# A change to a kernel

A Trainium2 kernel in Tile. Each change is traced through the code before it is run; then its result is given, and at the end why.

## The inputs

From the reference program:

~~~python
D_MODEL = 1024
BATCH = 1
SEQ = 1024
DEPTH = 1
DEC_BATCH = 8
DEC_SEQ = 16
PAST_LEN = 1024
CHUNK = 64
Q_BLOCK = 128
HG_HEADS = 4
HG_DK = 128
HG_DV = 128
MLA_HEADS = 4
MLA_NOPE = 128
MLA_ROPE = 64
MLA_V = 128
Q_LORA = 384
KV_LORA = 256
ROPE_THETA = 10000.0
MLA_SCALE = (MLA_NOPE + MLA_ROPE) ** -0.5
MIX_WIDTH = HG_HEADS * HG_DV + MLA_HEADS * MLA_V
IN_WIDTH = 2 * HG_HEADS * HG_DK + 2 * HG_HEADS * HG_DV + Q_LORA + KV_LORA + MLA_ROPE
D_FF = 2816
CONV_W = 3
EPS = 1e-6
kernel_name = 'hymba_hgrn2_mla_convglu_adaln_stream_step'
_drawn_inputs = setup_inputs
def setup_inputs(seed: int = 0) -> dict:
    key = jax.random.key(seed)
    ks = jax.random.split(key, 26)
    D = D_MODEL
    L = DEPTH
    def nrm(k, shape, scale):
        return jax.random.normal(k, shape, jnp.float32) * scale
    return {
        'x_prompt': nrm(ks[0], (BATCH, SEQ, D), 1.0),
        'x_sample': nrm(ks[1], (DEC_BATCH, DEC_SEQ, D), 1.0),
        'c_prompt': nrm(ks[2], (BATCH, D), 1.0),
        'c_sample': nrm(ks[3], (DEC_BATCH, D), 1.0),
        'cache_kv_latent': nrm(ks[4], (L, DEC_BATCH, PAST_LEN, KV_LORA), 1.0),
        'cache_k_rope': nrm(ks[5], (L, DEC_BATCH, PAST_LEN, MLA_ROPE), 1.0),
        'state_hgrn': nrm(ks[6], (L, DEC_BATCH, HG_HEADS, HG_DK, HG_DV), 0.5),
        'state_ffn_conv': nrm(ks[7], (L, DEC_BATCH, CONV_W - 1, D_FF), 1.0),
        'w_ada': nrm(ks[8], (L, D, 6 * D), 0.5 * D ** -0.5),
        'b_ada': nrm(ks[9], (L, 6 * D), 0.01),
        'norm_mix_gain': 1.0 + nrm(ks[10], (L, D), 0.02),
        'w_in': nrm(ks[11], (L, D, IN_WIDTH), D ** -0.5),
        'hg_lb_logits': nrm(ks[12], (L + 1, HG_HEADS * HG_DK), 0.1),
        'hg_norm_gain': 1.0 + nrm(ks[13], (L, HG_DV), 0.02),
        'mla_q_norm_gain': 1.0 + nrm(ks[14], (L, Q_LORA), 0.02),
        'mla_kv_norm_gain': 1.0 + nrm(ks[15], (L, KV_LORA), 0.02),
        'w_uq': nrm(ks[16], (L, Q_LORA, MLA_HEADS * (MLA_NOPE + MLA_ROPE)), Q_LORA ** -0.5),
        'w_uk': nrm(ks[17], (L, KV_LORA, MLA_HEADS, MLA_NOPE), KV_LORA ** -0.5),
        'w_uv': nrm(ks[18], (L, KV_LORA, MLA_HEADS, MLA_V), KV_LORA ** -0.5),
        'w_out': nrm(ks[19], (L, MIX_WIDTH, D), MIX_WIDTH ** -0.5),
        'norm_ffn_gain': 1.0 + nrm(ks[20], (L, D), 0.02),
        'w_up': nrm(ks[21], (L, D, 2 * D_FF), D ** -0.5),
        'conv_w': nrm(ks[22], (L, CONV_W, D_FF), CONV_W ** -0.5),
        'conv_b': nrm(ks[23], (L, D_FF), 0.01),
        'w_down': nrm(ks[24], (L, D_FF, D), D_FF ** -0.5),
        'final_norm_gain': 1.0 + nrm(ks[25], (D,), 0.02),
    }
def setup_inputs(seed=0):
    import zlib
    import numpy as np
    out = dict(_drawn_inputs(seed))
    spreads = {}
    factors = {'cache_kv_latent': 5.074,
     'cache_k_rope': 8.0,
     'norm_mix_gain': 2.996,
     'hg_norm_gain': 8.0,
     'mla_q_norm_gain': 8.0,
     'mla_kv_norm_gain': 3.011,
     'w_uq': 2.827,
     'w_uk': 3.138,
     'norm_ffn_gain': 8.876,
     'conv_b': 37.322,
     'final_norm_gain': 7.757}
    for name, (base, spread) in spreads.items():
        noise = np.random.default_rng([zlib.crc32(name.encode()), seed]).standard_normal(out[name].shape)
        drawn = base * np.exp(spread * noise) if base else spread * noise
        out[name] = __import__('jax').numpy.asarray(drawn.astype(out[name].dtype))
    for name, factor in factors.items():
        out[name] = (out[name] * factor).astype(out[name].dtype)
    return out
~~~

## The kernel

This version passes the check below. Parts that the changes do not touch are left out, as marked.

~~~python
import math
from contextlib import ExitStack
from itertools import chain
import numpy as np
import concourse.bacc as bacc
import concourse.bass as bass
import concourse.tile as tile
from concourse import mybir
from concourse.bass_utils import run_bass_kernel_spmd
F32 = mybir.dt.float32
F32R = mybir.dt.float32r
U8 = mybir.dt.uint8
AF = mybir.ActivationFunctionType
ALU = mybir.AluOpType
AX = mybir.AxisListType
P = 128
DM = 1024
SEQ = 1024
NB = 8
DS = 16
NSMP = NB * DS
T = SEQ + NSMP
PAST = 1024
HH = 4
QL = 384
KVL = 256
ROPE = 64
DFF = 2816
NFF = DFF // P
EPS = 1e-6
SCALE = (128 + 64) ** -0.5
HSCALE = 128 ** -0.5
KT = DM // P
TG = 384
NTG = 3
NT = T // P
HALF = T // 4
EXT = 2 + SEQ + NB * (DS + 2)
CV = EXT - 2
NEG = -3.0e38
SH1, SC1, G1, SH2, SC2, G2 = range(6)
ADA_BLOCKS = (
    [((SC1, i), (SH1, i)) for i in range(8)]
    + [((G1, 2 * i), (G1, 2 * i + 1)) for i in range(4)]
    + [((SC2, i), (SH2, i)) for i in range(8)]
    + [((G2, 2 * i), (G2, 2 * i + 1)) for i in range(4)]
)
V_BADA = 0
V_GMIX = 48
V_GFFN = 56
V_GFIN = 64
V_QG = 72
V_KVG = 75
V_HGG = 77
V_LB = 78
V_CW = 86
V_CB = 152
NV = 174
FB11, FB22, FB21, FT1, FT2, FT3, FT4 = range(7)
LEVELS = (0, 1, 2, 4, 8, 16)
def _masks():
    m = np.zeros((P, len(LEVELS), 32), np.float32)
    s = np.arange(P) % 32
    t = np.arange(32)
    for i, h in enumerate(LEVELS):
        if h == 0:
            ok = s[:, None] == t[None, :]
        else:
            ok = (
                (s[:, None] // (2 * h) == t[None, :] // (2 * h))
                & ((s[:, None] // h) % 2 == 0)
                & ((t[None, :] // h) % 2 == 1)
            )
        m[:, i] = ok
    return m
def _rope_tables():
    half = ROPE // 2
    inv = (10000.0 ** (-np.arange(half) / half)).astype(np.float32)
    pos = np.concatenate([np.arange(SEQ), np.tile(PAST + np.arange(DS), NB)]).astype(np.float32)
    ang = (pos[None, :] * inv[:, None]).astype(np.float32)
    cos = np.cos(ang.astype(np.float64)).astype(np.float32)
    sin = np.sin(ang.astype(np.float64)).astype(np.float32)
    return np.tile(cos, (4, 1)), np.concatenate([-sin, sin, -sin, sin], 0)
# ... lines 84 to 98 left out
    def unit(a):
        return a.reshape(a.shape[0] // P, P, a.shape[1]).transpose(1, 0, 2)
    def cols(a, o, n=P):
        return unit(a[:, o:o + n])
# ... lines 103 to 128 left out
    def ch(a):
        return a.reshape(-1, P).T
# ... lines 131 to 146 left out
OUTS = {
# ... lines 148 to 172 left out
class Layer:
    def __init__(self, tc, I, O, ctx):
        self.tc, self.nc, self.I, self.O = tc, tc.nc, I, O
        e = ctx.enter_context
        self.cp = e(tc.tile_pool(name="cp", bufs=1))
        self.pp = e(tc.tile_pool(name="pp", bufs=1, space=bass.MemoryType.PSUM))
        self.dp = e(tc.tile_pool(name="dp", bufs=1, space=bass.MemoryType.DRAM))
        self.wp = e(tc.tile_pool(name="wp", bufs=1))
        self.up = e(tc.tile_pool(name="up", bufs=1))
        self.n = 0
        self.slabs = {}
        self.bg, self.slow = [], []
    def name(self, s):
        self.n += 1
        return f"{s}{self.n}"
    def u(self, shape=(P, T), dt=F32, s="u"):
        return self.up.tile(list(shape), dt, tag="u", bufs=24, name=self.name(s))
    def b(self, shape=(P, T), dt=F32, s="b"):
        return self.up.tile(list(shape), dt, tag="b", bufs=12, name=self.name(s))
    def s(self, shape, dt=F32):
        return self.up.tile(list(shape), dt, tag="s", bufs=6, name=self.name("s"))
    def t(self, n=1, k="t"):
        return self.up.tile([P, n], F32, tag="t", bufs=12, name=self.name(k))
    def ps(self, tag="mm"):
        return self.pp.tile([P, 512], F32, tag=tag, bufs=4, name=self.name(tag))
    def w(self, shape, dt=F32):
        return self.wp.tile(list(shape), dt, tag="w", bufs=7, name=self.name("w"))
    def slab(self, kind, i, dt):
        if (kind, i, dt) not in self.slabs:
            self.slabs.pop((kind, i, F32 if dt == F32R else F32R), None)
            n = self.name(kind)
            if kind == "W":
                t = self.wp.tile([P, DM], dt, tag="w", bufs=7, name=n)
            else:
                t = self.up.tile([P, T if kind == "U" else EXT], dt, tag=kind.lower(), bufs=24 if kind == "U" else 12, name=n)
            self.slabs[kind, i, dt] = t
        return self.slabs[kind, i, dt]
    def U(self, i, n=T):
        return self.slab("U", i, F32R)[:, :n]
    def B(self, i, n=T, dt=F32):
        return self.slab("B", i, dt)[:, :n]
    def W(self, i, dt=F32R, n=DM):
        return self.slab("W", i, dt)[:, :n]
    def const(self, shape, dt=F32):
        return self.cp.tile(list(shape), dt, name=self.name("c"))
    def step(self, n):
        for _ in range(n):
            self.advance(self.bg)
        for _ in range(2):
            self.advance(self.slow)
    def advance(self, gens):
        for g in list(gens):
            if next(g, self) is self:
                gens.remove(g)
    def drain(self, gens=None):
        while gens or (gens is None and self.bg):
            self.advance(gens or self.bg)
    def wload(self, src, shape, eng=None, new=None):
        nc = self.nc
        w = new or self.w
        raw, hi, lo = w(shape), w(shape, F32R), w(shape, F32R)
# ... lines 234 to 242 left out
        return hi, lo
    def split(self, hi, lo, raw):
        self.nc.scalar.copy(hi, raw)
        self.nc.vector.tensor_sub(lo, raw, hi.bitcast(F32))
    def mm3(self, out, w, x, start, stop):
        mm = self.nc.tensor.matmul
        mm(out, lhsT=w[0], rhs=x[0], start=start, stop=False)
        mm(out, lhsT=w[0], rhs=x[1], start=False, stop=False)
        mm(out, lhsT=w[1], rhs=x[0], start=False, stop=stop)
    def rstd(self, r, v, l):
        nc = self.nc
        nc.scalar.activation(l, v, AF.Ln)
        nc.scalar.activation(r, l, AF.Exp, scale=-0.5)
        nc.vector.tensor_mul(l, r, r)
        nc.vector.scalar_tensor_tensor(l, v, -0.5, l, op0=ALU.mult, op1=ALU.mult)
        nc.vector.scalar_tensor_tensor(r, l, 1.5, r, op0=ALU.add, op1=ALU.mult)
    def ms(self, v, sq, n, tag="bg"):
        nc = self.nc
        w = sq.shape[-1]
        for o in range(0, w, 512):
            m = min(512, w - o)
            p = self.ps(tag)
            nc.tensor.matmul(p[:, :m], lhsT=self.ones, rhs=sq[:, o:o + m], start=True, stop=True)
            nc.vector.tensor_scalar(v[:, o:o + m], p[:, :m], 1.0 / n, EPS, op0=ALU.mult, op1=ALU.add)
    def explog(self):
        self.tc.keep_in_program_order(self.nc.scalar.preload_act_table_set("natural_log_exp_and_others"))
    def constants(self):
        nc, I = self.nc, self.I
        self.vec = self.const([P, NV])
        cst = self.const([P, 2 * P + 24])
        self.ident, self.ones = cst[:, :P], cst[:, P:2 * P]
        self.sel, self.of4, self.of2 = cst[:, 2 * P:2 * P + 18], cst[:, 2 * P + 18:2 * P + 22], cst[:, 2 * P + 22:]
        self.msk = self.const([P, len(LEVELS), 32], U8)
        self.mod = self.const([P, 6, KT, 9])
# ... lines 277 to 284 left out
        self.xs = [self.b(s="x") for _ in range(KT)]
# ... lines 286 to 290 left out
    def prepare(self):
        nc, I = self.nc, self.I
# ... lines 293 to 300 left out
        V = self.vec
# ... lines 302 to 316 left out
    def masks(self):
        mf = self.s([P, len(LEVELS), 32])
        self.nc.sync.dma_start(mf, self.I["msk"])
        self.nc.vector.tensor_copy(self.msk, mf)
    def ada_load(self, b, new=None):
        w = [(new or self.u)([P, 4, 256], s="wa") for _ in range(2)]
        for i in range(2):
            self.nc.sync.dma_start(w[i], self.I["w_ada"][b, :, 4 * i:4 * i + 4])
        return w
    def ada_mm(self, part, sc, w, first, last):
        for half in range(2):
            for j in range(4):
                self.nc.tensor.matmul(
                    part[32 * j:32 * j + 32, :256], lhsT=sc[:, 4 * half + j], rhs=w[half][:, j],
                    start=first and half == 0, stop=last and half == 1, tile_position=(0, 32 * j),
                )
    def ada_out(self, part, bs):
        nc = self.nc
        n = len(bs)
# ... lines 336 to 338 left out
        res = self.ps("bg")
# ... lines 340 to 352 left out
    def ada(self, b, w):
        part = self.ps("bg")
        self.ada_mm(part, self.sc[0], w, True, True)
        yield from self.ada_out(part, (b,))
    def ada_rest(self):
        for b in range(8, 24, 2):
            part = None
            for i in range(2):
                w = self.ada_load(b + i, self.b)
                yield
                part = part or self.ps("bg")
                self.ada_mm(part, self.sc[i], w, i == 0, i == 1)
            yield from self.ada_out(part, (b, b + 1))
    def smod(self, m, i):
        return self.mod[:, m, i, 1:9].unsqueeze(2).to_broadcast([P, NB, DS])
    def modulate(self, t, kt, sc, sh, lo, hi):
        nc = self.nc
        n = min(hi, SEQ) - lo
        if n > 0:
            nc.scalar.activation(t[:, :n], t[:, :n], AF.Identity, bias=self.mod[:, sh, kt, 0:1], scale=self.mod[:, sc, kt, 0:1])
        if hi > SEQ:
            v = t[:, n:].rearrange("p (b t) -> p b t", t=DS)
            nc.vector.tensor_mul(v, v, self.smod(sc, kt))
            nc.vector.tensor_add(v, v, self.smod(sh, kt))
    def front(self):
        nc, I = self.nc, self.I
        cs = [slice(TG * g, TG * g + TG) for g in range(NTG)]
        xs = self.xs
        h = self.h = [(self.u(dt=F32R, s="hh"), self.u(dt=F32R, s="hl")) for _ in range(KT)]
        r = {}
        def load(g):
            for kt in range(KT):
                nc.sync.dma_start(xs[kt][:, cs[g]], I["x"][kt, :, cs[g]])
        def weight(src, shape, new):
            raw, hi, lo = [f(shape, t) for f, t in zip(new, (F32, F32R, F32R))]
            nc.sync.dma_start(raw, src)
            def convert(eng, between=None):
                nc.scalar.copy(hi, raw)
                if between:
                    between()
                eng.tensor_sub(lo, raw, hi.bitcast(F32))
            return (hi, lo), convert
        def stats(g):
            c = cs[g]
            p = self.ps("bg")
# ... lines 398 to 416 left out
        def prep(kt, g):
            lo, hi = TG * g, min(TG * g + TG, SEQ)
            x, sc, sh = xs[kt], self.mod[:, SC1, kt, 0:1], self.mod[:, SH1, kt, 0:1]
            c = slice(lo, hi)
            nc.vector.scalar_tensor_tensor(x[:, c], x[:, c], sc, r[g][:, :hi - lo], op0=ALU.mult, op1=ALU.mult)
            nc.scalar.activation(h[kt][0][:, c], x[:, c], AF.Identity, bias=sh)
            nc.vector.scalar_tensor_tensor(h[kt][1][:, c], x[:, c], sh, h[kt][0][:, c].bitcast(F32), op0=ALU.add, op1=ALU.subtract)
            if hi < TG * g + TG:
                c = slice(SEQ, T)
                nc.vector.tensor_mul(x[:, c], x[:, c], r[g][:, hi - lo:])
                self.modulate(x[:, c], kt, SC1, SH1, SEQ, T)
                self.split(h[kt][0][:, c], h[kt][1][:, c], x[:, c])
        w, u = self.w, self.u
        W, wa = [], []
        banks = []
        def mult_u(i, kt, g, bank=None):
            w, b = W[i][0], bank or banks[i]
            self.mm3(b[:, :TG], (w[0][:, kt], w[1][:, kt]), (h[kt][0][:, cs[g]], h[kt][1][:, cs[g]]), kt == 0, kt == KT - 1)
        def mult_v(kt, j, bank):
            c = slice(P * j, P * j + P)
            w = W[3 + kt // 4][0]
            self.mm3(bank[:, :256], (h[kt][0][:, c], h[kt][1][:, c]), (w[0][:, kt % 4], w[1][:, kt % 4]), kt == 0, kt == KT - 1)
        def unit_w(j):
            W.append(weight(I["w_in"][j], [P, KT, P], (w, w, w)))
        def half_w(i, new):
            W.append(weight(I["w_hi"][0, :, 4 * i:4 * i + 4], [P, 4, 256], new))
# ... lines 443 to 458 left out
            banks += [self.ps("mm") for _ in range(4)] + [self.ps("bg") for _ in range(2)]
# ... lines 460 to 471 left out
                def us():
                    for i in range(2 if kt < 1 else 3):
                        for k in range(0 if i == 2 and kt == 1 else kt, kt + 1):
                            mult_u(i, k, 0)
                def vs_(n):
                    for k in range(0 if n == 2 else n, n + 1):
                        for j in range(3):
                            mult_v(k, j, banks[3 + j])
# ... lines 480 to 496 left out
        def out_u(i, g, bank):
            if i == 2:
                nc.scalar.mul(outs[i][:, cs[g]], bank[:, :TG], HSCALE)
            else:
                nc.scalar.copy(outs[i][:, cs[g]], bank[:, :TG])
        def out_v(j, bank):
            for i in range(2):
                nc.scalar.copy(vs[i][:, j], bank[:, P * i:P * i + P])
# ... lines 505 to 509 left out
            b = [self.ps("mm") for _ in range(3)]
# ... lines 511 to 523 left out
                p = self.ps("mm")
# ... lines 525 to 528 left out
    def fill(self):
        while self.queue and len(self.ahead) < 2:
            self.ahead.append(self.wload(*self.queue.pop(0)))
    def next_weight(self):
        self.fill()
        w = self.ahead.pop(0)
        self.fill()
        return w
    def unit(self, j, scale=None, steps=4, new=None):
        nc = self.nc
        w = self.next_weight()
# ... lines 540 to 551 left out
        return o
    def vpair(self, pr, steps=3):
        nc = self.nc
        ws = [self.next_weight() for _ in range(2)]
# ... lines 556 to 568 left out
    def hgrn(self, hd, hf, hg, hq, v):
        nc, I = self.nc, self.I
# ... lines 571 to 585 left out
        A = self.s([P, NT, 32])
        AF_ = self.b([P, NT, P], s="AF")
        nc.gpsimd.memset(AF_, 0.0)
        for li, h in enumerate(LEVELS + (32,)):
# ... lines 590 to 592 left out
            else:
                X = self.b(s="X")
                def vw(a, i):
                    return a[:, :ns].rearrange("p (n two h) -> p n two h", two=2, h=h)[:, :, i]
# ... lines 597 to 612 left out
            pb = self.ps("bg")
# ... lines 614 to 635 left out
        X = self.b([P, 8, 2, 64], s="X")
        def half(a, i):
            return a[:, :SEQ].rearrange("p (j c t) -> p j c t", c=2, t=64)[:, :, i]
# ... lines 639 to 649 left out
        pb = self.ps("bg")
# ... lines 651 to 661 left out
            pb = self.ps("bg")
# ... lines 663 to 666 left out
        S = self.b([P, 8, P], s="S")
        for o in range(0, 8, 4):
            pb = self.ps("bg")
# ... lines 670 to 683 left out
        pu = [self.ps("bg") for _ in range(2)]
# ... lines 685 to 691 left out
        pb = self.ps("bg")
# ... lines 693 to 699 left out
        ot, sq = self.b(s="ot"), self.b(s="sq")
# ... lines 701 to 703 left out
            pb = self.ps("bg")
# ... lines 705 to 720 left out
            p = self.ps("bg")[:, :TG]
# ... lines 722 to 729 left out
    def phase_b(self):
        self.mix = [self.dp.tile([P, T], F32, name=self.name("mix")) for _ in range(8)]
# ... lines 732 to 749 left out
        acc, sq = self.b(s="acc"), self.b(s="sq")
# ... lines 751 to 778 left out
    def latent_q(self, cq):
        yield from self.normed(cq, V_QG, QL)
        for t in cq:
            hi, lo = self.u(dt=F32R, s="cqh"), self.u(dt=F32R, s="cql")
            self.split(hi, lo, t)
            self.cqs.append((hi, lo))
            yield
    def latent_kv(self, lat):
        nc = self.nc
        yield from self.normed(lat, V_KVG, KVL)
        for j, t in enumerate(lat):
            nc.scalar.dma_start(self.O["lat_o"][j], t)
            hi, lo = self.b([P, SEQ], F32R, s="lh"), self.b([P, SEQ], F32R, s="ll")
            self.split(hi, lo, t[:, :SEQ])
            nc.gpsimd.tensor_copy(self.lat_s[:, j], t[:, SEQ:])
            self.lats.append((hi, lo))
            yield
    def rope_k(self, kp):
        nc = self.nc
        yield from self.rope(kp, self.b)
        nc.scalar.dma_start(self.O["kpe_o"], kp[:ROPE])
        self.kph, self.kpl = self.b([P, SEQ], F32R, s="kh"), self.b([P, SEQ], F32R, s="kl")
        self.split(self.kph, self.kpl, kp[:, :SEQ])
        nc.scalar.copy(self.kp_s, kp[:, SEQ:])
        yield
# ... lines 804 to 821 left out
        nc, I, V = self.nc, self.I, self.vec
# ... lines 823 to 832 left out
        lat.append(self.unit(15, steps=2, new=self.b))
        lat.append(self.unit(16, steps=2, new=self.b))
# ... lines 835 to 842 left out
        order = (4, 0, 1, 2, 3, 5)
# ... lines 844 to 886 left out
    def keys(self, pr):
        nc = self.nc
        K = []
# ... lines 890 to 901 left out
        V = []
# ... lines 903 to 917 left out
        for p, _ in pieces:
# ... lines 919 to 936 left out
        nc, mm = self.nc, self.nc.tensor.matmul
# ... lines 938 to 966 left out
            pb = self.ps("bg")
# ... lines 968 to 981 left out
        po = self.ps("bg")
# ... lines 983 to 994 left out
    def sample_mla(self):
        nc, I, mm = self.nc, self.I, self.nc.tensor.matmul
# ... lines 997 to 1000 left out
            p = self.ps("bg")
# ... lines 1002 to 1006 left out
        p = self.ps("bg")
# ... lines 1008 to 1010 left out
        for pr in range(NB // 2):
# ... lines 1012 to 1041 left out
            pb = self.ps("bg")
# ... lines 1043 to 1046 left out
                ps.append(self.ps("bg"))
# ... lines 1048 to 1068 left out
            PT = self.u([P, NT, P], s="PT")
            for o in range(0, NT, 4):
                m = min(4, NT - o)
                pb = self.ps("bg")
# ... lines 1073 to 1077 left out
            po = self.ps("bg")
# ... lines 1079 to 1085 left out
            pb = self.ps("bg")
# ... lines 1087 to 1094 left out
        pb = self.ps("bg")
# ... lines 1096 to 1103 left out
    def phase_c(self):
# ... lines 1105 to 1107 left out
        for pr in range(2):
            K, V = self.keys(pr)
# ... lines 1110 to 1123 left out
        self.values(soft[0], soft[1], self.weights_t(soft[1], soft[2]), soft[3])
    def sumsq(self, acc, x, first, eng=None):
        nc = self.nc
        eng = eng or nc.gpsimd
        if first:
            nc.scalar.activation(acc, x, AF.Square)
        else:
            sq = self.s([P, TG])
            nc.scalar.activation(sq, x, AF.Square)
            eng.tensor_add(acc, acc, sq)
    def out_weights(self):
        nc = self.nc
        while self.queue and not self.ahead:
            i = self.n_out % 2
            self.n_out += 1
            raw, hi, lo = [a.rearrange("p (k n) -> p k n", n=P) for a in (self.W(5 + i, F32), self.W(2 * i), self.W(2 * i + 1))]
            nc.sync.dma_start(raw, self.I["w_out"][self.queue.pop(0)])
            with self.tc.high_priority():
                nc.scalar.copy(hi, raw)
                nc.vector.tensor_sub(lo[:, :7], raw[:, :7], hi[:, :7].bitcast(F32))
                nc.gpsimd.tensor_sub(lo[:, 7:], raw[:, 7:], hi[:, 7:].bitcast(F32))
            self.ahead.append((hi, lo))
    def mixed(self, hf, ms):
        nc = self.nc
        n = 2 * HALF
        for k in range(0, KT, 2):
            raw, hi, lo = self.u([P, 2, n], s="mr"), self.u([P, 2, n], F32R, s="mh"), self.u([P, 2, n], F32R, s="ml")
            for i in range(2):
                nc.sync.dma_start(raw[:, i], self.mix[k + i][:, n * hf:n * hf + n])
            self.split(hi, lo, raw)
            ms += [(hi[:, i], lo[:, i]) for i in range(2)]
            yield
    def x2_slab(self, hf, k):
        if hf == 1 and k > 1:
            if k not in self.x2_more:
                self.x2_more[k] = self.u([P, 2, 2 * HALF], s="x2")
            return self.x2_more[k]
        return self.B((4, 6)[hf] + k).rearrange("p (two n) -> p two n", two=2)
    def proj_out(self, hf, ms, steps):
        nc = self.nc
        n = 2 * HALF
        base = n * hf
        st = self.B((10, 8)[hf]).rearrange("p (two n) -> p two n", two=2)
        acc, sq = st[:, 0], st[:, 1]
        self.x2_more, kept = {}, self.kept
        order = ((0, 1, 2, 3, 4, 5, 6, 7), (6, 7, 0, 1, 2, 3, 4, 5))[hf]
        for i, d in enumerate(order):
            x2 = self.x2_slab(hf, d % 4)[:, d // 4]
            nc.sync.dma_start(x2, self.I["x"][d, :, base:base + n])
            if hf and i < 2:
                w = kept[i]
            else:
                w = self.ahead.pop(0)
            if i < KT - 1 if hf == 0 else i:
                self.out_weights()
            self.kept = self.kept[-1:] + [w]
            for c in (slice(0, HALF), slice(HALF, n)):
                p = self.ps()
                for k in range(KT):
                    self.mm3(p[:, :HALF], (w[0][:, k], w[1][:, k]), [a[:, c] for a in ms[k]], k == 0, k == KT - 1)
                self.residual(x2[:, c], p, d, base + c.start, G1)
                self.step(steps)
            nc.scalar.dma_start(self.x2d[d][:, base:base + n], x2)
            nc.scalar.activation(sq if i else acc, x2, AF.Square)
            if i:
                nc.vector.tensor_add(acc, acc, sq)
        return acc
    def form_slabs(self, hf):
        if hf == 0:
            s = [self.U(i) for i in range(14)]
        else:
            s = [self.U(i) for i in range(14, 20)] + [self.B(i, T, F32R) for i in range(4, 8)] + [self.U(i) for i in range(20, 24)]
        s = [a.rearrange("p (k n) -> p k n", n=HALF) for a in s]
        order = (FB11, FB21, FB22, FT1, FT2, FT4, FT3)
        return {f: (s[2 * i], s[2 * i + 1]) for i, f in enumerate(order)}
    def norm2(self, hf, acc, forms):
        nc = self.nc
        n = 2 * HALF
        base = n * hf
        rv = self.B((11, 3)[hf]).rearrange("p (two n) -> p two n", two=2)
        r, v = rv[:, 0], rv[:, 1]
        for i in range(2):
            c = slice(HALF * i, HALF * i + HALF)
            p = self.ps("bg")[:, :HALF]
            nc.tensor.matmul(p, lhsT=self.ones, rhs=acc[:, c], start=True, stop=True)
            nc.vector.tensor_scalar(v[:, c], p, 1.0 / DM, EPS, op0=ALU.mult, op1=ALU.add)
        yield
        self.rstd(r, v, acc if hf == 0 else self.B(2, n))
        yield
        xs = [self.x2_slab(hf, k) for k in range(4)]
        forms.update(self.form_slabs(hf))
        if hf == 0:
            bs = [self.B(i).rearrange("p (k n) -> p k n", n=HALF) for i in range(4)]
        else:
            bs = [self.B(2).rearrange("p (k n) -> p k n", n=HALF)] + [self.u([P, 4, HALF], s="nb") for _ in range(3)]
        b12, b11, b22, b21 = bs
        for k in (2, 3, 0, 1):
            x = xs[k]
            nc.vector.tensor_mul(x, x, r.unsqueeze(1).to_broadcast([P, 2, n]))
            for i, outs in enumerate(((b12, b11), (b22, b21))):
                d = k + 4 * i
                for c, o in enumerate(outs):
                    lo = base + HALF * c
                    m = max(0, min(HALF, SEQ - lo))
                    nc.scalar.activation(o[:, k, :m], x[:, i, HALF * c:HALF * c + m], AF.Identity, bias=self.mod[:, SH2, d, 0:1], scale=self.mod[:, SC2, d, 0:1])
                    if m < HALF:
                        y, z = [a.rearrange("p (b t) -> p b t", t=DS) for a in (x[:, i, HALF * c + m:HALF * c + HALF], o[:, k, m:])]
                        nc.gpsimd.tensor_mul(z, y, self.smod(SC2, d))
                        nc.gpsimd.tensor_add(z, z, self.smod(SH2, d))
            yield
        def split(f, x):
            self.split(*forms[f], x)
        split(FB11, b11)
        yield
        split(FB21, b21)
        yield
        nc.vector.tensor_sub(b11, b12, b11)
        split(FB22, b22)
        yield
        nc.vector.tensor_sub(b12, b22, b12)
        nc.vector.tensor_sub(b22, b22, b11)
        split(FT1, b11)
        yield
        split(FT2, b22)
        nc.vector.tensor_sub(b21, b21, b22)
        yield
        split(FT4, b21)
        yield
        split(FT3, b12)
        yield
    def residual(self, x2, p, d, lo, m):
        nc = self.nc
        n = x2.shape[-1]
        k = min(n, SEQ - lo)
        nc.vector.scalar_tensor_tensor(x2[:, :k], p[:, :k], self.mod[:, m, d, 0:1], x2[:, :k], op0=ALU.mult, op1=ALU.add)
        if k < n:
            t = self.tmp()
            nc.vector.tensor_mul(t.rearrange("p (b t) -> p b t", t=DS), p[:, k:n].rearrange("p (b t) -> p b t", t=DS), self.smod(m, d))
            (nc.gpsimd if m == G1 else nc.vector).tensor_add(x2[:, k:], x2[:, k:], t)
    def phase_d(self):
        self.x2d = [self.dp.tile([P, T], F32, name=self.name("x2d")) for _ in range(KT)]
        self.forms = {}, {}
        ms0, ms1 = [], []
        self.drain([self.mixed(0, ms0)])
        self.bg = [chain(*self.bg, self.mixed(1, ms1))]
        acc0 = self.proj_out(0, ms0, 2)
        self.drain()
        self.drain(self.slow) if self.slow else None
        self.bg.append(self.norm2(0, acc0, self.forms[0]))
        for _ in range(6):
            self.advance(self.bg)
        acc1 = self.proj_out(1, ms1, 1)
        self.drain()
        self.prep = self.prepare_up(0)
        self.pieces = [next(self.prep) for _ in range(7)]
        self.drain([self.norm2(1, acc1, self.forms[1])])
    def prepare_up(self, j):
        nc, I = self.nc, self.I
        a, v = [self.B(i, DM).rearrange("p (k n) -> p k n", n=P) for i in (10, 11)]
        nc.sync.dma_start(a, I["w_up"][j, 0])
        nc.sync.dma_start(v, I["w_up"][j, 1])
        yield
        def form(i, x):
            t = self.W(i).rearrange("p (two k n) -> p two k n", two=2, n=P)
            self.split(t[:, 0], t[:, 1], x)
            return t[:, 0], t[:, 1]
        hi, lo = [self.W(i).rearrange("p (k n) -> p k n", n=P) for i in (0, 1)]
        self.split(hi, lo, a)
        yield [(hi[:, :4], lo[:, :4]), (hi[:, 4:], lo[:, 4:])]
        s1 = self.slab("B", 9, F32)[:, T // 2:T // 2 + 512].rearrange("p (k n) -> p k n", n=P)
        nc.vector.tensor_add(s1, v[:, :4], v[:, 4:])
        nc.vector.tensor_sub(v[:, :4], a[:, :4], v[:, :4])
        nc.vector.tensor_sub(a[:, :4], s1, a[:, :4])
        yield form(2, a[:, :4])
        yield form(3, s1)
        yield form(4, v[:, :4])
        yield form(5, v[:, 4:])
        nc.vector.tensor_sub(a[:, 4:], a[:, 4:], a[:, :4])
        yield form(6, a[:, 4:])
    def tmp(self):
        return self.s([P, P])
    def ffn(self):
        nc = self.nc
        self.gd = [self.dp.tile([P, T], F32, name=self.name("gd")) for _ in range(NFF)]
        sin, sout = self.s([P, NFF, NB, 2]), self.s([P, NFF, 9, 2])
        nc.sync.dma_start(sin, self.I["st_c"])
        for j in range(NFF):
            self.up_pair(j, sin, sout)
        nc.scalar.dma_start(self.O["cv_o"], sout)
        self.down()
    def up_pair(self, j, sin, sout):
        nc, V = self.nc, self.vec
        e = self.slab("B", (1, 3)[j % 2], F32)
        c, v = self.slab("B", 2, F32), self.B(0 if j < NFF - 1 else 1)
        nc.gpsimd.memset(e[:, :2], 0.0)
        nc.gpsimd.tensor_copy(self.seqs(e, 2)[:, :, :2], sin[:, j])
        (_, (a11, a12), s2, s1, s3, a22, s4) = self.pieces
        nxt = self.prepare_up(j + 1) if j + 1 < NFF else iter(())
        self.pieces = [next(nxt, None)]
        X, Y, W = {}, {}, {}
        p1, u3 = [self.slab("B", i, F32)[:, :T // 2].rearrange("p (h n) -> p h n", h=2) for i in (8, 9)]
        u2 = self.slab("B", 8, F32)[:, T // 2:T].rearrange("p (h n) -> p h n", h=2)
        def mult(acc, w, f, h, start, stop):
            hi, lo = self.forms[h][f]
            out = acc[h][:, :HALF]
            for k in range(4):
                for i, (l, x) in enumerate(((w[0], hi), (w[0], lo), (w[1], hi))):
                    nc.tensor.matmul(out, lhsT=l[:, k], rhs=x[:, k], start=start and k == 0 and i == 0, stop=stop and k == 3 and i == 2, skip_group_check=True)
        def snap(t, h):
            nc.scalar.copy(t[:, h], X[h][:, :HALF])
        def put_a(s, acc, h, i):
            lo = 2 * HALF * h + HALF * i
            hi = min(lo + HALF, SEQ)
            nc.vector.tensor_add(e[:, 2 + lo:2 + hi], s[:, h, :hi - lo], acc[h][:, :hi - lo])
            if hi - lo < HALF:
                x, y = [q.rearrange("p (b t) -> p b t", t=DS) for q in (s[:, h, hi - lo:], acc[h][:, hi - lo:HALF])]
                nc.vector.tensor_add(self.seqs(e, 2)[:, :, 2:], x, y)
        def do_p1(h):
            X[h] = self.ps("mm")
            mult(X, a11, FB11, h, True, True)
            snap(p1, h)
        def do_p2(h):
            Y[h] = self.ps("bg")
            mult(Y, a12, FB21, h, True, True)
            put_a(p1, Y, h, 1)
        def do_p6(h):
            mult(X, s2, FT2, h, False, True)
            snap(u2, h)
        def do_p5(h):
            W[h] = self.ps("bg")
            mult(W, s1, FT1, h, True, True)
        def do_p7(h):
            mult(X, s3, FT3, h, False, True)
            snap(u3, h)
            o = 2 * HALF * h
            nc.vector.tensor_add(v[:, o:o + HALF], u3[:, h], W[h][:, :HALF])
        def do_p4(h):
            mult(X, a22, FT4, h, False, True)
            o = 2 * HALF * h + HALF
            nc.scalar.copy(v[:, o:o + HALF], X[h][:, :HALF])
        def do_p3(h):
            mult(W, s4, FB22, h, False, True)
            put_a(u2, W, h, 0)
        steps = (do_p1, do_p2, do_p6, do_p5, do_p7, do_p4, do_p3)
        def more():
            self.pieces.append(next(nxt, None))
        if j in (0, NFF - 1):
            for h in range(2):
                for f in steps:
                    f(h)
            for _ in range(5):
                more()
        else:
            for i, f in enumerate(steps):
                for h in range(2):
                    f(h)
                if i >= 2:
                    more()
        nc.gpsimd.tensor_copy(sout[:, j, :NB], e[:, SEQ:SEQ + 18 * 8].rearrange("p (n c) -> p n c", c=18)[:, :, :2])
        nc.gpsimd.tensor_copy(sout[:, j, NB], e[:, EXT - 2:])
        w = [V[:, V_CW + NFF * i + j:V_CW + NFF * i + j + 1] for i in range(3)]
        nc.scalar.activation(c[:, :CV], e[:, :CV], AF.Identity, bias=V[:, V_CB + j:V_CB + j + 1], scale=w[0])
        for i in (1, 2):
            nc.vector.scalar_tensor_tensor(c[:, :CV], e[:, i:i + CV], w[i], c[:, :CV], op0=ALU.mult, op1=ALU.add)
        nc.scalar.activation(c[:, :CV], c[:, :CV], AF.Gelu)
        nc.vector.tensor_mul(v[:, :SEQ], v[:, :SEQ], c[:, :SEQ])
        vs = v[:, SEQ:].rearrange("p (b t) -> p b t", t=DS)
        nc.vector.tensor_mul(vs, vs, self.seqs(c, 2)[:, :, :DS])
        nc.scalar.dma_start(self.gd[j], v)
        more()
    def down(self):
        nc, I, V = self.nc, self.I, self.vec
        LAST = 2
        count = 0
        def two(a):
            return a[:, :896].rearrange("p (two n) -> p two n", two=2)
        wraw = [self.B(10, DM), self.B(11, DM)] + [self.W(i, F32) for i in range(4)]
        graw = [self.B(0, 896)] + [self.W(i, F32, 896) for i in (4, 5)]
# ... lines 1402 to 1423 left out
            pd = [self.ps("bg" if d < 4 else "mm") for d in range(KT - 1)]
            def mult(d, j, w, g):
                self.mm3(pd[d][:, :n], [a[:, P * d:P * d + P] for a in w], g, j == 0, j == NFF - 1)
# ... lines 1427 to 1434 left out
            pd.append(self.ps("mm"))
# ... lines 1436 to 1461 left out
        self.drain()
    def seqs(self, a, o):
        return a[:, SEQ + o:SEQ + o + NB * (DS + 2)].rearrange("p (b t) -> p b t", t=DS + 2)
    def pool_d(self, c):
        return (1, 2, 4) if c.start == 0 else () if c.stop == T else (1, 2, 3, 5, 6, 7)
    def final(self, c, x2, parts, v, r):
        nc = self.nc
        last = c.start == 0
# ... lines 1470 to 1487 left out
def body(tc, I, O):
    with ExitStack() as ctx:
        L = Layer(tc, I, O, ctx)
        L.constants()
        L.phase_b()
        L.phase_c()
        L.phase_d()
        L.ffn()
def kernel(**inputs):
    arrays = layout(inputs)
    nc = bacc.Bacc("TRN2", target_bir_lowering=False, num_devices=1)
    I = {k: nc.dram_tensor(f"in_{k}", a.shape, mybir.dt.from_np(a.dtype), kind="ExternalInput").ap() for k, a in arrays.items()}
    O = {k: nc.dram_tensor(f"out_{k}", list(s), F32, kind="ExternalOutput").ap() for k, s in OUTS.items()}
    with tile.TileContext(nc) as tc:
        body(tc, I, O)
    r = run_bass_kernel_spmd(nc, [{f"in_{k}": a for k, a in arrays.items()}], core_ids=[0])
    return unlayout({k: r.results[0][f"out_{k}"] for k in OUTS})
~~~

## The check

Each version is built for the chip and then run in the instruction-level simulator with its race detector on. The run must end, and the outputs must be finite and agree with the reference within bounds. A version can fail by a data race, a semaphore race, a deadlock, NaN or inf, wrong values, a read of memory that it has not written, or a refusal by the build. The simulator fills memory that was never written with NaN and refuses most reads of bytes that still belong to an earlier tile. Tile gives a tile its slot at its first write; tiles of one tag take their slots in the order in which the code first writes them, while other ready work may be reordered; a deadlock over slots is found when the kernel is built.

## Change 1, to the kernel above

~~~diff
--- before.py
+++ after.py
@@ -1,5 +1,5 @@
 import math
-from contextlib import ExitStack
+from contextlib import ExitStack, nullcontext
 from itertools import chain
 import numpy as np
 import concourse.bacc as bacc
@@ -56,7 +56,7 @@
 V_CW = 86
 V_CB = 152
 NV = 174
-FB11, FB22, FB21, FT1, FT2, FT3, FT4 = range(7)
+FB11, FB22, FB21, FT1, FT2, FT3, FT4, FB12 = range(8)
 LEVELS = (0, 1, 2, 4, 8, 16)
 def _masks():
     m = np.zeros((P, len(LEVELS), 32), np.float32)
@@ -1155,6 +1155,8 @@
             yield
     def x2_slab(self, hf, k):
         if hf == 1 and k > 1:
+            if k == 3:
+                return self.B(4).rearrange("p (two n) -> p two n", two=2)
             if k not in self.x2_more:
                 self.x2_more[k] = self.u([P, 2, 2 * HALF], s="x2")
             return self.x2_more[k]
@@ -1166,6 +1168,7 @@
         st = self.B((10, 8)[hf]).rearrange("p (two n) -> p two n", two=2)
         acc, sq = st[:, 0], st[:, 1]
         self.x2_more, kept = {}, self.kept
+        v = self.B(3, 2 * n)[:, n:] if hf else None
         order = ((0, 1, 2, 3, 4, 5, 6, 7), (6, 7, 0, 1, 2, 3, 4, 5))[hf]
         for i, d in enumerate(order):
             x2 = self.x2_slab(hf, d % 4)[:, d // 4]
@@ -1177,17 +1180,30 @@
             if i < KT - 1 if hf == 0 else i:
                 self.out_weights()
             self.kept = self.kept[-1:] + [w]
+            end = hf == 1 and i == KT - 1
             for c in (slice(0, HALF), slice(HALF, n)):
                 p = self.ps()
                 for k in range(KT):
                     self.mm3(p[:, :HALF], (w[0][:, k], w[1][:, k]), [a[:, c] for a in ms[k]], k == 0, k == KT - 1)
-                self.residual(x2[:, c], p, d, base + c.start, G1)
+                    if end and c.start and k == KT - 2:
+                        self.mean(acc, v, slice(0, HALF))
+                with self.tc.high_priority() if end else nullcontext():
+                    self.residual(x2[:, c], p, d, base + c.start, G1)
+                    if end:
+                        nc.scalar.activation(sq[:, c], x2[:, c], AF.Square)
+                        nc.vector.tensor_add(acc[:, c], acc[:, c], sq[:, c])
                 self.step(steps)
             nc.scalar.dma_start(self.x2d[d][:, base:base + n], x2)
-            nc.scalar.activation(sq if i else acc, x2, AF.Square)
-            if i:
-                nc.vector.tensor_add(acc, acc, sq)
-        return acc
+            if not end:
+                nc.scalar.activation(sq if i else acc, x2, AF.Square)
+                if i:
+                    nc.vector.tensor_add(acc, acc, sq)
+        return acc, sq
+    def mean(self, acc, v, c):
+        nc = self.nc
+        p = self.ps("bg")[:, :HALF]
+        nc.tensor.matmul(p, lhsT=self.ones, rhs=acc[:, c], start=True, stop=True)
+        nc.vector.tensor_scalar(v[:, c], p, 1.0 / DM, EPS, op0=ALU.mult, op1=ALU.add)
     def form_slabs(self, hf):
         if hf == 0:
             s = [self.U(i) for i in range(14)]
@@ -1196,61 +1212,80 @@
         s = [a.rearrange("p (k n) -> p k n", n=HALF) for a in s]
         order = (FB11, FB21, FB22, FT1, FT2, FT4, FT3)
         return {f: (s[2 * i], s[2 * i + 1]) for i, f in enumerate(order)}
-    def norm2(self, hf, acc, forms):
+    def norm2(self, acc, forms):
         nc = self.nc
         n = 2 * HALF
-        base = n * hf
-        rv = self.B((11, 3)[hf]).rearrange("p (two n) -> p two n", two=2)
+        rv = self.B(11).rearrange("p (two n) -> p two n", two=2)
         r, v = rv[:, 0], rv[:, 1]
         for i in range(2):
-            c = slice(HALF * i, HALF * i + HALF)
-            p = self.ps("bg")[:, :HALF]
-            nc.tensor.matmul(p, lhsT=self.ones, rhs=acc[:, c], start=True, stop=True)
-            nc.vector.tensor_scalar(v[:, c], p, 1.0 / DM, EPS, op0=ALU.mult, op1=ALU.add)
-        yield
-        self.rstd(r, v, acc if hf == 0 else self.B(2, n))
-        yield
-        xs = [self.x2_slab(hf, k) for k in range(4)]
-        forms.update(self.form_slabs(hf))
-        if hf == 0:
-            bs = [self.B(i).rearrange("p (k n) -> p k n", n=HALF) for i in range(4)]
-        else:
-            bs = [self.B(2).rearrange("p (k n) -> p k n", n=HALF)] + [self.u([P, 4, HALF], s="nb") for _ in range(3)]
+            self.mean(acc, v, slice(HALF * i, HALF * i + HALF))
+        yield
+        self.rstd(r, v, acc)
+        yield
+        forms.update(self.form_slabs(0))
+        bs = [self.B(i).rearrange("p (k n) -> p k n", n=HALF) for i in range(4)]
         b12, b11, b22, b21 = bs
-        for k in (2, 3, 0, 1):
-            x = xs[k]
+        for k in range(4):
+            x = self.x2_slab(0, k)
             nc.vector.tensor_mul(x, x, r.unsqueeze(1).to_broadcast([P, 2, n]))
             for i, outs in enumerate(((b12, b11), (b22, b21))):
-                d = k + 4 * i
                 for c, o in enumerate(outs):
-                    lo = base + HALF * c
-                    m = max(0, min(HALF, SEQ - lo))
-                    nc.scalar.activation(o[:, k, :m], x[:, i, HALF * c:HALF * c + m], AF.Identity, bias=self.mod[:, SH2, d, 0:1], scale=self.mod[:, SC2, d, 0:1])
-                    if m < HALF:
-                        y, z = [a.rearrange("p (b t) -> p b t", t=DS) for a in (x[:, i, HALF * c + m:HALF * c + HALF], o[:, k, m:])]
-                        nc.gpsimd.tensor_mul(z, y, self.smod(SC2, d))
-                        nc.gpsimd.tensor_add(z, z, self.smod(SH2, d))
+                    self.shifted(o[:, k], x[:, i, HALF * c:HALF * c + HALF], k + 4 * i)
             yield
-        def split(f, x):
-            self.split(*forms[f], x)
-        split(FB11, b11)
-        yield
-        split(FB21, b21)
-        yield
+        for f, b in ((FB11, b11), (FB21, b21), (FB22, b22)):
+            self.split(*forms[f], b)
+            yield
+        yield from self.sums(bs, forms)
+    def shifted(self, o, x, d):
+        self.nc.scalar.activation(o, x, AF.Identity, bias=self.mod[:, SH2, d, 0:1], scale=self.mod[:, SC2, d, 0:1])
+    def sums(self, bs, forms):
+        nc = self.nc
+        b12, b11, b22, b21 = bs
         nc.vector.tensor_sub(b11, b12, b11)
-        split(FB22, b22)
-        yield
         nc.vector.tensor_sub(b12, b22, b12)
         nc.vector.tensor_sub(b22, b22, b11)
-        split(FT1, b11)
-        yield
-        split(FT2, b22)
+        self.split(*forms[FT2], b22)
+        yield
+        self.split(*forms[FT1], b11)
+        yield
+        self.split(*forms[FT3], b12)
         nc.vector.tensor_sub(b21, b21, b22)
         yield
-        split(FT4, b21)
-        yield
-        split(FT3, b12)
-        yield
+        self.split(*forms[FT4], b21)
+        yield
+    def norm2_late(self, acc, sq, forms):
+        nc = self.nc
+        n = 2 * HALF
+        m = HALF - P
+        rv = self.B(3).rearrange("p (two n) -> p two n", two=2)
+        r, v = rv[:, 0], rv[:, 1]
+        xs = [self.x2_slab(1, k) for k in range(4)]
+        b12 = self.B(2).rearrange("p (k n) -> p k n", n=HALF)
+        b11, b22, b21 = [self.u([P, 4, HALF], s="nb") for _ in range(3)]
+        forms.update(self.form_slabs(1))
+        forms[FB12] = forms[FT1]
+        for c in range(2):
+            cs = slice(HALF * c, HALF * c + HALF)
+            if c:
+                self.mean(acc, v, cs)
+            self.rstd(r[:, cs], v[:, cs], sq[:, cs])
+            for k in (2, 3, 0, 1):
+                x = xs[k][:, :, cs]
+                nc.vector.tensor_mul(x, x, r[:, cs].unsqueeze(1).to_broadcast([P, 2, HALF]))
+                for i, o in enumerate((b12, b22) if c else (b11, b21)):
+                    if c:
+                        nc.gpsimd.tensor_copy(o[:, k, m:], x[:, i, m:])
+                        self.shifted(o[:, k, :m], x[:, i, :m], k + 4 * i)
+                    else:
+                        self.shifted(o[:, k], x[:, i], k + 4 * i)
+            for i, (f, o) in enumerate(((FB12, b12), (FB22, b22)) if c else ((FB11, b11), (FB21, b21))):
+                if c:
+                    z = o[:, :, m:].rearrange("p k (b t) -> p k b t", t=DS)
+                    for op, w in ((nc.vector.tensor_mul, SC2), (nc.vector.tensor_add, SH2)):
+                        op(z, z, self.mod[:, w, 4 * i:4 * i + 4, 1:].unsqueeze(3).to_broadcast([P, 4, NB, DS]))
+                self.split(*forms[f], o)
+            yield
+        yield from self.sums((b12, b11, b22, b21), forms)
     def residual(self, x2, p, d, lo, m):
         nc = self.nc
         n = x2.shape[-1]
@@ -1266,17 +1301,18 @@
         ms0, ms1 = [], []
         self.drain([self.mixed(0, ms0)])
         self.bg = [chain(*self.bg, self.mixed(1, ms1))]
-        acc0 = self.proj_out(0, ms0, 2)
+        acc0, _ = self.proj_out(0, ms0, 2)
         self.drain()
         self.drain(self.slow) if self.slow else None
-        self.bg.append(self.norm2(0, acc0, self.forms[0]))
+        self.bg.append(self.norm2(acc0, self.forms[0]))
         for _ in range(6):
             self.advance(self.bg)
-        acc1 = self.proj_out(1, ms1, 1)
+        acc1, sq1 = self.proj_out(1, ms1, 1)
         self.drain()
         self.prep = self.prepare_up(0)
         self.pieces = [next(self.prep) for _ in range(7)]
-        self.drain([self.norm2(1, acc1, self.forms[1])])
+        self.late = self.norm2_late(acc1, sq1, self.forms[1])
+        next(self.late)
     def prepare_up(self, j):
         nc, I = self.nc, self.I
         a, v = [self.B(i, DM).rearrange("p (k n) -> p k n", n=P) for i in (10, 11)]
@@ -1290,6 +1326,11 @@
         hi, lo = [self.W(i).rearrange("p (k n) -> p k n", n=P) for i in (0, 1)]
         self.split(hi, lo, a)
         yield [(hi[:, :4], lo[:, :4]), (hi[:, 4:], lo[:, 4:])]
+        if j == 0:
+            t = [self.s([P, 3, P], F32R) for _ in range(3)]
+            self.split(t[0], t[1], v[:, :3])
+            self.split(t[2][:, 0], t[2][:, 1], v[:, 3])
+            self.v0 = [[t[i][:, k] for k in range(3)] + [t[2][:, i]] for i in range(2)]
         s1 = self.slab("B", 9, F32)[:, T // 2:T // 2 + 512].rearrange("p (k n) -> p k n", n=P)
         nc.vector.tensor_add(s1, v[:, :4], v[:, 4:])
         nc.vector.tensor_sub(v[:, :4], a[:, :4], v[:, :4])
@@ -1331,8 +1372,10 @@
                     nc.tensor.matmul(out, lhsT=l[:, k], rhs=x[:, k], start=start and k == 0 and i == 0, stop=stop and k == 3 and i == 2, skip_group_check=True)
         def snap(t, h):
             nc.scalar.copy(t[:, h], X[h][:, :HALF])
+        def at(h, i):
+            return 2 * HALF * h + HALF * (i if h == 0 else 1 - i)
         def put_a(s, acc, h, i):
-            lo = 2 * HALF * h + HALF * i
+            lo = at(h, i)
             hi = min(lo + HALF, SEQ)
             nc.vector.tensor_add(e[:, 2 + lo:2 + hi], s[:, h, :hi - lo], acc[h][:, :hi - lo])
             if hi - lo < HALF:
@@ -1355,11 +1398,11 @@
         def do_p7(h):
             mult(X, s3, FT3, h, False, True)
             snap(u3, h)
-            o = 2 * HALF * h
+            o = at(h, 0)
             nc.vector.tensor_add(v[:, o:o + HALF], u3[:, h], W[h][:, :HALF])
         def do_p4(h):
             mult(X, a22, FT4, h, False, True)
-            o = 2 * HALF * h + HALF
+            o = at(h, 1)
             nc.scalar.copy(v[:, o:o + HALF], X[h][:, :HALF])
         def do_p3(h):
             mult(W, s4, FB22, h, False, True)
@@ -1367,12 +1410,40 @@
         steps = (do_p1, do_p2, do_p6, do_p5, do_p7, do_p4, do_p3)
         def more():
             self.pieces.append(next(nxt, None))
-        if j in (0, NFF - 1):
+        def plain(i, f1, f2, tag, order):
+            g, u = self.ps(tag), self.ps(tag)
+            ws = [[[[a[:, k] for k in range(4)] for a in m] for m in (a11, a12)], [self.v0, [[a[:, k] for k in range(4)] for a in a22]]]
+            seq = [(k, q, b) for k in order for q in range(2) for b in range(2)] if i else [(k, q, b) for q in range(2) for k in order for b in range(2)]
+            for k, q, b in seq:
+                hi, lo = self.forms[1][(f1, f2)[b]]
+                w = ws[q][b]
+                self.mm3((g, u)[q][:, :HALF], (w[0][k], w[1][k]), (hi[:, k], lo[:, k]), k == order[0] and b == 0, k == order[-1] and b == 1)
+            lo = at(1, i)
+            hi = min(lo + HALF, SEQ)
+            nc.scalar.copy(e[:, 2 + lo:2 + hi], g[:, :hi - lo])
+            if hi - lo < HALF:
+                nc.scalar.copy(self.seqs(e, 2)[:, :, 2:], g[:, hi - lo:HALF].rearrange("p (b t) -> p b t", t=DS))
+            nc.scalar.copy(v[:, lo:lo + HALF], u[:, :HALF])
+        if j == 0:
+            for i, f in enumerate(steps):
+                f(0)
+                if i == 1:
+                    next(self.late)
+            plain(1, FB11, FB21, "mm", (2, 3, 0, 1))
+            plain(0, FB12, FB22, "bg", (2, 3, 0, 1))
+            more()
+            next(self.late)
+            next(self.late)
+            more()
+            more()
+            for _ in self.late:
+                pass
+            for _ in range(2):
+                more()
+        elif j == NFF - 1:
             for h in range(2):
                 for f in steps:
                     f(h)
-            for _ in range(5):
-                more()
         else:
             for i, f in enumerate(steps):
                 for h in range(2):
~~~

### Trace

1. The diff, hunk by hunk.
- Import of `nullcontext`; new form name `FB12` = 7.
- `x2_slab`: for hf 1, k = 3 moves from a "u" tile to `B(4)`.
- `proj_out`: fetches `v` = upper half of `B(3)`. On the last d it squares and accumulates per column half, calls `mean` on half 0 between matmuls, and returns `acc, sq`.
- `mean`: one "bg" bank, 288 columns.
- `norm2` becomes hf 0 only, k in order 0..3; `shifted` and `sums` are new, and `sums` has a new split order.
- `norm2_late`: three "u" tiles, `B(2)`, `B(3)`, and the hf 1 forms, with `FB12` aliasing FT1.
- `phase_d`: runs only the first part of `norm2_late`.
- `prepare_up(0)`: three [P,3,P] "s" tiles for `v0`.
- `up_pair`: hf 1 columns are swapped through `at`; j = 0 uses `plain` for hf 1 and interleaves `self.late`.

2. Is `B(4)` still read by the first half when d = 7 loads into it? `norm2` is advanced six times before `proj_out(1)`: mean, rstd, then k = 0, 1, 2, 3. The read `nc.vector.tensor_mul(x, x, r...)` and the activations on slab k = 0 are traced at the third advance, ahead of the DMA. Tile orders the overwrite after them. Closed.

3. Does `mean` on `B(3)` overwrite `b21` of `norm2`? That generator has 12 yields (1 + 1 + 4 + 3 + 3). Six advances precede `proj_out(1)`, and 15 steps have run by the second column half of i = 7. The generator is exhausted, so b21 is dead. Closed by the count 21 > 12.

4. Aliases on `B(8)` at j = 0. `acc` is columns 0..575 and `sq` 576..1151. `do_p1(0)` snaps into `p1[:, 0]`, columns 0..287, which is acc half 0, already consumed. `next(self.late)` after step i = 1 reads acc half 1 (288..575) and uses sq half 1 (864..1151) as scratch. Only h = 0 of `p1` and `u2` is written at j = 0. No clash.

5. `FB12` shares the FT1 slabs. `plain(0, FB12, FB22, ...)` is traced before the two `next(self.late)` calls, the second of which does `self.split(*forms[FT1], b11)`. Tile's WAR edge holds the write. The data are right at each read.

6. "s" tag, six slots: three `v0` tiles, then `sin` and `sout`, make five. The new tile is 1536 bytes and `sout` is 1584, so the slot does not grow. Pieces at j = 0: one at the start, 1 + 2 + 2 + 1 from `more`, total 7 as unpacked. Both hold.

7. PSUM at j = 0. `X[0]` takes "mm"; `Y[0]`, the mean bank and `W[0]` take "bg"; `plain` takes two "mm" and two "bg". Four buffers per tag suffice, since `Y[0]` and the mean bank are evacuated before the second `plain` needs slots. GpSimd's new copy `nc.gpsimd.tensor_copy(o[:, k, m:], x[:, i, m:])` has SBUF on both sides, which the Trainium skill's PSUM page permits by barring GpSimd only from PSUM.

8. "b" tag. `form_slabs(1)` creates new F32R tiles for B4..B7. B4 and B5 are first written by the FB12 split in the c = 1 pass, after the last read of the F32 `B(4)` (`xs[3]`); the old B5 was finished in `norm2`. B6 and B7 are first written by FT2, after `xs[0]` and `xs[1]` are done. Twelve slots are enough.

9. "u" tag, 24 slots, shared by `u()` and the U slabs (`bufs=24`). `form_slabs(0)` takes U0..U13, and every `up_pair` through j = 21 reads them, so 14 slots stay held. For hf 1 the list is U14..U19, B4..B7, U20..U23 paired with `(FB11, FB21, FB22, FT1, FT2, FT4, FT3)`. FB11, FB21 and FB22 therefore use U14..U19, FT1 and FT2 use B4..B7, FT4 uses U20 and U21, and FT3 uses U22 and U23. That is ten "u" tiles, so all final forms fill exactly 24.

10. Does the temporary population ever exceed 24? In first-write order:
- c = 0: 14 + x2_more[2] + b11 + b21 = 17, then U14..U17 gives 21.
- c = 1: b22 gives 22; x2_more[2] ends with its last reads (21); U18 and U19 give 23.
- `sums`, FT2 and FT1: no "u" slot taken; b11 ends after the FT1 split, leaving 22 (14 + 6 + b22 + b21).
- FT3: U22 and U23 bring 24, a full pool.
- `nc.vector.tensor_sub(b21, b21, b22)` ends b22: 23.
- FT4: `nc.scalar.copy(hi, raw)` writes U20: 24. Then `nc.vector.tensor_sub(lo, raw, hi.bitcast(F32))` first writes U21 and needs a 25th slot.

11. Can any of the 24 be freed before that subtraction? Holders are U0..U13, U14..U19, U22, U23, b21 and U20. The subtraction itself reads b21 (raw) and U20 (hi), so b21 cannot be released first. The remaining 22 forms have readers in j = 1 and on to j = 21. The j = 1 sequence runs `do_p4(1)`, which reads `forms[1][FT4]` including U21, before any later matmul; the PSUM skill page states that matmuls start and complete in program order. So the last readers of the other forms sit behind the read of U21. The cycle is closed.

12. Did the removed order avoid it? The old text split FT4 before FT3: 14 + 6 + b21 + U20 + U21 = 23, b21 then ended, and FT3, whose raw operand b12 is `B(2)`, raised it to 24. The new `sums` puts `self.split(*forms[FT3], b12)` first. For hf 0 this is harmless because all four raws are B slabs; for hf 1, b21 comes from `self.u(..., s="nb")`. Moving x2 k = 3 to `B(4)` does not help here, because x2_more is already gone.

13. Weighing. The aliases on B3, B4 and B8 and the shared FT1 slab all close. The "u" pool is one slot short at the lo part of FT4 for the second half, on every schedule that keeps first writes of a tag in code order. Slot deadlocks are found at build, ahead of any simulated fault. The forecast is that the build reports a deadlock over the "u" slots.

Verdict before the run: it deadlocks (chance of passing: 5 in 100).

### Result

The version deadlocked.

~~~text
DeadlockException: Deadlock detected!
Tile W1342_13039 (needed by I-13066, InstDMACopy from kernel.py::1480) is waiting for a slot of tag 'w' of pool 'wp' (bufs=7); all of that tag's slots are held by W1022_6802, W1023_6803, W1164_8129, W1165_8132, W1166_8136, W987_6697, W988_6698.
Tile B1348_13045 (needed by I-13579, InstDMACopy from kernel.py::1516) is waiting for a slot of tag 'b' of pool 'up' (bufs=12); all of that tag's slots are held by B1019_6798, B1112_7540, B1129_7566, B1130_7567, B1131_7568, B1132_7569, B1133_7590, B1163_8121, B1176_8148, B1177_8149, B1178_8150, B1179_8151.
Tile U1181_8153 (needed by I-8461, InstTensorTensor from kernel.py::246) is waiting for a slot of tag 'u' of pool 'up' (bufs=24); all of that tag's slots are held by U1115_7552, U1116_7553, U1117_7554, U1118_7555, U1119_7556, U1120_7557, U1121_7558, U1122_7559, U1123_7560, U1124_7561, U1125_7562, U1126_7563, U1127_7564, U1128_7565, U1170_8142, U1171_8143, U1172_8144, U1173_8145, U1174_8146, U1175_8147, U1180_8152, U1182_8154, U1183_8155, nb1169_8141.
Tile mm1229_8932 (needed by I-8933, InstMatmult from kernel.py::1372) is waiting for a slot of tag 'mm' of pool 'pp' (bufs=4); all of that tag's slots are held by mm1217_8496, mm1222_8700, mm1223_8714, mm1228_8918.
If the tiles on a line above must be live at the same time, raise bufs= for their tag or give some of them another tag.
  line 1572, in kernel: with tile.TileContext(nc) as tc:
~~~

## Trying a fix

Steps 10 to 12 found it: `U1181_8153`, the lo part of FT4, waits at `I-8461`, the subtraction in `split`, which itself reads `nb1169` and `U1180`. FT3's `U1182` and `U1183` took the last two slots. FT4 must be split first, so that `nb1169` ends.

~~~diff
--- before.py
+++ after.py
@@ -1249,8 +1249,8 @@
         self.split(*forms[FT1], b11)
         yield
+        nc.vector.tensor_sub(b21, b21, b22)
+        self.split(*forms[FT4], b21)
+        yield
         self.split(*forms[FT3], b12)
-        nc.vector.tensor_sub(b21, b21, b22)
-        yield
-        self.split(*forms[FT4], b21)
         yield
     def norm2_late(self, acc, sq, forms):
~~~

After `b22` ends, 14 + 6 + `b21` is 21; FT4 makes 23, `b21` then ends, and FT3 makes 24, exactly full. The values hold, since FT3 reads only `b12`, which neither moved line touches, and the number of yields is unchanged. The `mm` line fits `X[1]` of j = 1 stuck before FT4, a consequence; the `w` and `b` waits come later still. The remaining risk is a fault in the aliases of `B(3)`, `B(4)` or `B(8)` that the deadlock hid. Chance of passing: 85 in 100.

The patched version passed the check.

The run confirms the slot count and shows no second fault behind the deadlock; the patched version was not run on a chip. The patch cures the fault, since `b21` now ends before U22 and U23 are written. It gives up the FT3-before-FT4 split order, in the first half too, where `sums` is shared and the raws are B slabs; the rest of the change stays. No other printed place needs mending.

## Why change 1 failed

The deciding rule comes from the check's text: a slot is taken at first write, and tiles of one tag are first written in code order. An instruction that needs a slot of a full pool can never start when every holder's last use is that instruction itself or can only run after it.

On a chip. The build stops while the instructions are being ordered, so no program exists and nothing reaches a chip.

The trace in hindsight. The forecast of a deadlock was right, and step 10 decided it; step 12's counts of 23 and 24 also recount. Step 3 is false where it says "12 yields (1 + 1 + 4 + 3 + 3)": `sums` in the failing version yields four times, so the total is 13. Its conclusion stands, since 6 + 15 = 21 advances still exceed it. Step 11 gives a wrong ground: it puts every later matmul behind `do_p4(1)` of j = 1 by program order, but Tile may reorder ready work. At six PSUM tiles per `up_pair` from j = 1 on, the mm holders are one bank of j = 1 (mm1217), two of j = 2 (mm1222, mm1223) and one of j = 3 (mm1228), so matmuls of later pairs were placed first. Its conclusion stands: the stalled `do_p4(1)` must read `W(5)` before `prepare_up(2)` rewrites it, so the j = 2 banks stay held too and j = 3 stops for want of an mm slot, long before the last readers at j = 21. The patched version keeps the aliases of steps 2 to 5, the "s" and PSUM use of steps 6 and 7 and the "b" count of step 8, and its pass settles those doubts for the simulator.

To carry over. When a change reorders the first writes of tiles that share a tag, recount the live tiles at each first write. Where the pool is full, check that some holder's last use can run before the instruction that needs the slot, and is not that instruction itself.
